# A change to a kernel

A Trainium2 kernel in raw Bass. Each change is traced through the code before it is run; then its result is given, and at the end why.

## The inputs

From the reference program:

~~~python
D_MODEL = 2048
BATCH = 1
SEQ = 256
DEPTH = 1
MEM_LEN = 256
EPS = 1e-6
D_FF = 5504
MLA_HEADS = 8
MLA_NOPE = 128
MLA_ROPE = 64
MLA_QK = MLA_NOPE + MLA_ROPE
MLA_V = 128
MLA_Q_RANK = 512
MLA_KV_RANK = 256
ROPE_BASE = 10000.0
Q_BLOCK = 128
HG_HEADS = 8
HG_DK = 128
HG_DV = 128
HG_CHUNK = 64
MLA_WIDTH = MLA_HEADS * MLA_V
HG_WIDTH = HG_HEADS * HG_DV
MIX_WIDTH = MLA_WIDTH + HG_WIDTH
HG_KW = HG_HEADS * HG_DK
IN_SIZES = (MLA_Q_RANK, MLA_KV_RANK, MLA_ROPE, HG_KW, HG_KW, HG_WIDTH, HG_WIDTH)
IN_COLS = int(sum(IN_SIZES))
IN_SPLITS = [int(v) for v in np.cumsum(IN_SIZES)[:-1]]
MEM_HEADS = 4
MEM_HD = 128
MEM_WIDTH = MEM_HEADS * MEM_HD
kernel_name = "hymba_mla_hgrn2_macaron_layer"
~~~

## The kernel

This version passes the check below. Parts that the changes do not touch are left out, as marked.

~~~python
from contextlib import ExitStack
import numpy as np
import concourse.bass as bass
from concourse import mybir
F32 = mybir.dt.float32
F32R = mybir.dt.float32r
I32 = mybir.dt.int32
U8 = mybir.dt.uint8
ALU = mybir.AluOpType
ACT = mybir.ActivationFunctionType
AX = mybir.AxisListType.X
P = 128
NW = 512
RAW = 4
SPLIT = 2
EPS = 1e-6
RH = 32
HALF = P // 2
LEVELS = 8
TWO_PI = 2 * np.pi
PI_1 = 6.28125
PI_2 = float(np.float32(round((TWO_PI - PI_1) * 2 ** 20) / 2 ** 20))
PI_3 = TWO_PI - PI_1 - PI_2
ROUND = 1.5 * 2 ** 23
class Done:
    def __init__(self, eng, sem):
        self.eng, self.sem, self.n = eng, sem, 0
    def __call__(self, ins):
        ins.then_inc(self.sem, 1)
        self.n += 1
    def wait(self):
        if self.n:
            self.eng.wait_ge(self.sem, self.n)
def down_tiles(tiles):
    return [min(4, tiles - k) for k in range(0, tiles, 4)]
def halves(tiles, width):
    n = (tiles + 1) // 2 * width
    return (0, n), (n, tiles * width)
def over(ap, n):
    return ap.unsqueeze(2).broadcast_to([ap.shape[0], ap.shape[1], n])
def under(ap, n):
    return ap.unsqueeze(1).broadcast_to([ap.shape[0], n, ap.shape[1]])
def uppers(ap, level):
    return ap.rearrange("p (n u m) -> p n u m", u=2, m=2 ** (level - 1))[:, :, 1, :]
def layer(nc, a, out):
    SEQ, D = a["x"].shape[1:]
    MEM = a["mem"].shape[1]
    FF = a["ffn1_w_gate"].shape[2]
    TT, MT = SEQ // P, MEM // P
    KD, DB = D // P, D // NW
    FT, FA = FF // P, 24
    HALVES = ((0, FA), (FA, FT - FA))
    ROPE = 2 * RH
    QR = a["mla_q_a_norm"].shape[1] // P
    KR = a["mla_kv_a_norm"].shape[1] // P
    QK = a["mla_q_norm"].shape[1]
    AH = a["mla_w_q_up"].shape[2] // QK
    HG = a["hg_lb_logits"].shape[1] // P
    HH = HG // 2
    XH = a["xattn_w_o"].shape[1] // P
    SCALE, X_SCALE = float(QK) ** -0.5, float(P) ** -0.5
    ctx = ExitStack()
    with ctx:
        def sb(name, shape, dt=F32):
            return ctx.enter_context(nc.sbuf_tensor(name, shape, dt))
        def sem(name):
            return ctx.enter_context(nc.semaphore(name))
        x = sb("x_res", [P, TT, D])
        raw = sb("w_raw", [P, RAW, 4 * NW])
        w_hi = sb("w_hi", [P, SPLIT, 4 * NW], F32R)
        w_lo = sb("w_lo", [P, SPLIT, 4 * NW], F32R)
# ... lines 72 to 89 left out
        KB = 1024
# ... lines 91 to 93 left out
        def at(name, kb, shape, dt=F32):
            n = 4
            for v in shape[1:]:
                n *= v
            assert kb * KB + n <= slab_bytes, name
            return nc.alloc_sbuf_tensor_at(name, shape, dt, offset=base + int(kb * KB))
# ... lines 100 to 123 left out
        AT = at("AT", A0 + 24, [P, HG, 3, P])
        V = at("V", A0 + 36, [P, TT, HG * P])
        G = at("G", A0 + 44, [P, TT, HG * P])
# ... lines 127 to 153 left out
        acc = ctx.enter_context(nc.psum_tensor("acc", [P, 2, TT, NW], F32))
        tr = ctx.enter_context(nc.psum_tensor("tr", [P, 2, NW], F32))
        small = ctx.enter_context(nc.psum_tensor("small", [P, 2, NW], F32))
        loaded = [sem(f"raw_loaded{s}") for s in range(RAW)]
        hi_done = sem("hi_done")
        lo_done = sem("lo_done")
        slot_used = sem("slot_used")
# ... lines 161 to 176 left out
        def ev(name):
            if name not in named:
                named[name] = sem(name)
            return named[name]
        GAIN_ROWS = [("mem_norm", KD), ("ffn1_norm", KD), ("mix_norm", KD), ("xattn_norm", KD), ("ffn2_norm", KD),
# ... lines 182 to 187 left out
        NORMS = {"mem": (MT, D), "x1": (TT, D), "memk": (MT * XH, P), "x2": (TT, D), "cq": (TT, QR * P), "ckv": (TT, KR * P),
# ... lines 189 to 194 left out
        KPE = c
        def cols(t, name, i=0, n=None):
            c = at_col[name] + i
            return t[:, c:c + (NORMS[name][0] if n is None else n)]
        slots, blocks, groups, splits, fills = {}, {}, {}, {}, {}
        count = {}
        def number(table, name, n=1):
            table[name] = count.get(id(table), 0)
            count[id(table)] = table[name] + n
        def number_ffn(f):
            for h in range(2):
                pairs = -(-HALVES[h][1] // 4)
                number(slots, (f, "up", h), 8 * pairs)
                number(blocks, (f, "up", h), 2 * pairs)
                number(groups, (f, "up", h), pairs)
                number(splits, (f, "up", h), pairs)
                number(slots, (f, "down", h), len(down_tiles(HALVES[h][1])) * DB)
                number(blocks, (f, "down", h), DB)
                if h == 1 and f == 1:
                    number(groups, (f, "down", h), DB)
                    number(splits, (f, "down", h), DB)
        MIX = ["hf0", "hq0", "cq", "ckv", "hi0", "hf1", "hq1", "hg0", "hi1", "hg1"]
        STEPS = LEVELS + 1
# ... lines 218 to 262 left out
        M = slots["mix"]
        FILL_ORDER = ([0, 1, 2, 4], [3, 5, 6, 7])
        ENTRY = {"x2": ((1, "down", 1), "mix_norm"), "x3": ("x_out", "xattn_norm"), "x4": ("x_o", "ffn2_norm")}
        LAST_BLOCK = {"x2": blocks[1, "down", 1] + DB - 1, "x3": blocks["w_out"] + DB - 1, "x4": blocks["w_o"] + DB - 1}
        FACTOR = {"x2": 0.5, "x3": 1.0, "x4": 1.0}
        MIX_WIDTH = {n: NW for n in MIX}
# ... lines 269 to 273 left out
                starts[f"{n}{h}"] = q0 + (2 * i + h) * NW
        block = ctx.enter_context(nc.Block())
        @block.sync
        def _(sp):
            def load(c, rep, src, tiles, width):
                if c >= RAW:
                    sp.wait_ge(lo_done, c + rep - RAW + 1)
                dst = raw[:, c % RAW, 0:tiles * width].rearrange("p (k n) -> p k n", k=tiles)
                sp.dma_start(dst, src).then_inc(loaded[c % RAW], 16)
            def rows_of(w, k0, tiles, cols):
                return w[k0 * P:(k0 + tiles) * P, cols].rearrange("(k p) n -> p k n", p=P)
            def load_ffn(f):
                wg, wu, wd = (a[f"ffn{f}_w_{n}"][0] for n in ("gate", "up", "down"))
                for h, (f0, tiles) in enumerate(HALVES):
                    c0, full = slots[f, "up", h], tiles // 4
                    def pair(c, rep, cols, width):
                        for b, w in enumerate((wg, wu)):
                            for s in range(4):
                                load(c + 4 * b + s, rep, rows_of(w, 4 * s, 4, cols), 4, width)
# ... lines 293 to 310 left out
            def load_first():
                for k in range(4):
                    sp.dma_start(raw[:, 0, k * NW:(k + 1) * NW], wg[k * P:(k + 1) * P, 0:NW]).then_inc(first_in[k], 16)
                for s in range(1, 4):
                    load(s, 0, rows_of(wg, 4 * s, 4, slice(0, NW)), 4, NW)
                for s in range(2):
                    load(4 + s, 0, rows_of(wu, 4 * s, 4, slice(0, NW)), 4, NW)
                for t in range(TT):
                    sp.dma_start(x[:, t, :], a["x"][0, t * P:(t + 1) * P, :]).then_inc(x_in, 16)
                for s in range(2, 4):
                    load(4 + s, 0, rows_of(wu, 4 * s, 4, slice(0, NW)), 4, NW)
                sp.dma_start(ident[:], a["ident"]).then_inc(ident_in, 16)
                load_constants()
            def load_memT():
                for b in range(2):
                    sp.wait_ge(tr_ready[b], groups["cat_mla"] + 2)
                sp.dma_start(memT[:], a["mem_turned"]).then_inc(memT_in, 16)
            def load_constants():
                sp.dma_start(mem_nat[:], a["mem"][0].rearrange("(t p) n -> p t n", p=P)).then_inc(mem_in, 16)
                sp.dma_start(mask_i[:], a["level_mask"]).then_inc(const_in, 16)
                sp.dma_start(causal[:], a["causal"]).then_inc(const_in, 16)
                sp.dma_start(freq[:], a["freq"]).then_inc(const_in, 16)
                with nc.allow_non_contiguous_dma(reason="one position for each partition"):
                    for t in range(TT):
                        sp.dma_start(pos_i[:, t:t + 1], a["positions"][0, t * P:(t + 1) * P].rearrange("(p o) -> p o", o=1)).then_inc(const_in, 16)
                for n, name in enumerate(("mla_q_norm", "mla_k_norm")):
                    sp.dma_start(pe_gain[:, n, :], a[name][0:1, P:QK].broadcast_to([P, ROPE])).then_inc(const_in, 16)
            load_ffn(1)
            for b, n in enumerate(MIX):
# ... lines 340 to 357 left out
            for j in range(DB):
                B = blocks[2, "down", 1] + j
                sp.wait_ge(acc_taken[B % 2], B // 2 + 1)
                sp.dma_start(out[0].rearrange("(t p) n -> p t n", p=P)[:, :, j * NW:(j + 1) * NW],
                             x[:, :, j * NW:(j + 1) * NW]).then_inc(out_done, 16)
            sp.wait_ge(out_done, 16 * DB)
        @block.gpsimd
        def _(pool):
            done = Done(pool, pool_done)
            def norm(name, factor=None):
                n, width = NORMS[name]
                pool.wait_ge(ev("sums_" + name), 1)
                done(nc.gpsimd.tensor_scalar(cols(rsq, name), cols(sums, name), 1.0 / width, EPS, ALU.mult, ALU.add))
                done.wait()
                ins = nc.gpsimd.tensor_tensor(cols(rsq, name), cols(rsq, name), half[:, 0:n], ALU.pow)
                if factor is not None:
                    done(ins)
                    done.wait()
                    ins = nc.gpsimd.tensor_scalar(cols(rsq, name), cols(rsq, name), factor, None, ALU.mult)
                ins.then_inc(ev("rsq_" + name), 1)
            def complement(h):
                pool.wait_ge(ev("forget"), h + 1)
                if h:
                    pool.wait_ge(small_ready[1], STEPS)
                nc.gpsimd.tensor_scalar(kxT[:], bT[:], -1.0, 1.0, ALU.mult, ALU.add).then_inc(ev("complement"), 1)
            def differences(k):
# ... lines 384 to 394 left out
                nc.gpsimd.tensor_tensor(w[:, :, 1, :], b[:, :, 1, :], mid, ALU.subtract)
                nc.gpsimd.tensor_tensor(w[:, :, 0, :], mid, b[:, :, 0, :], ALU.subtract).then_inc(ev("differences"), 1)
            done(nc.gpsimd.memset(half[:], -0.5))
            done.wait()
# ... lines 399 to 434 left out
        @block.scalar
        def _(act):
            done = Done(act, act_done)
            flat_stage = stage[:].rearrange("p a b -> p (a b)")
            def hi(c, rep, tiles, width):
                act.wait_ge(loaded[c % RAW], 16 * (c // RAW + (c % RAW > 0)) + rep * (16 // RAW))
                if c >= SPLIT:
                    act.wait_ge(slot_used, c + rep - SPLIT + 1)
                for n0, n1 in halves(tiles, width):
                    nc.scalar.activation(w_hi[:, c % SPLIT, n0:n1], raw[:, c % RAW, n0:n1], ACT.Copy).then_inc(hi_done, 1)
            def turned_hi(dst, tile0, g, rep, gain=None, tiles=4, same=False):
                for b in range(2):
                    m0, n = b * -(-tiles // 2), (-(-tiles // 2), tiles // 2)[b]
                    act.wait_ge(tr_ready[b], g + rep + 1)
                    if gain is None or same:
                        ins = nc.scalar.activation(dst[:, bass.ds(tile0 + m0, n), :], tr[:, b, 0:n * SEQ].rearrange("p (k t) -> p k t", k=n),
                                                   ACT.Copy, scale=1.0 if gain is None else gains[:, gain:gain + 1])
                    else:
                        for m in range(n):
                            k = tile0 + m0 + m
                            ins = nc.scalar.activation(dst[:, k, :], tr[:, b, m * SEQ:(m + 1) * SEQ], ACT.Copy,
                                                       scale=gains[:, gain + k:gain + k + 1])
                    ins.then_inc(t_hi, 1)
            def turned(dst, tile0, g, gain=None):
                for b in range(2):
                    act.wait_ge(tr_ready[b], g + 1)
                    ins = nc.scalar.activation(dst[:, tile0 + 2 * b:tile0 + 2 * b + 2, :], tr[:, b, :].rearrange("p (k t) -> p k t", k=2),
                                               ACT.Copy, scale=1.0 if gain is None else gains[:, gain:gain + 1])
                    ins.then_inc(tr_taken[b], 1)
            def square_sums(name, src):
                for t in range(src.shape[1]):
                    done.wait()
                    junk = flat_stage[:, 0:src.shape[2]] if name != "mem" else src[:, t, :]
                    ins = nc.scalar.activation(junk, src[:, t, :], ACT.Square, accum_out=cols(sums, name, t, 1))
                    if t == 0:
                        done(ins)
                ins.then_inc(ev("sums_" + name), 1)
                act.wait_ge(ev("sums_" + name), 1)
            def take(B, c_end, dst, func, scale, width=NW):
                act.wait_ge(slot_used, c_end)
                for t in range(TT):
                    ins = nc.scalar.activation(dst(t), acc[:, B % 2, t, 0:width], func, scale=scale[:, t:t + 1])
                ins.then_inc(acc_taken[B % 2], 1)
            def entry(name, s):
                key, gain = ENTRY[name]
                if s == 2:
                    turned_hi(hT_hi, 4 * (DB - 1), groups[key] + DB - 1, 0, gain=col[gain])
                if s == 3:
                    B = LAST_BLOCK[name]
                    act.wait_ge(acc_taken[B % 2], B // 2 + 1)
                    square_sums(name, x)
            def ffn(f, name):
                for h, (f0, tiles) in enumerate(HALVES):
                    c0, b0, g0 = slots[f, "up", h], blocks[f, "up", h], groups[f, "up", h]
                    full = tiles // 4
                    def pair(i, k, width=NW):
# ... lines 491 to 504 left out
                            square_sums("x1", x)
                            hi(c + 7, rep, 4, width)
                        if prev:
                            act.wait_ge(acc_taken[(b0 + 1) % 2], (b0 + 1) // 2 + k + i)
                        elif h == 0:
                            act.wait_ge(ev("rsq_" + name), 1)
                        act.wait_ge(slot_used, c + rep + 4)
                        for t in range(TT):
                            ins = nc.scalar.activation(gate[:, t, 0:width], acc[:, b0 % 2, t, 0:width], ACT.Silu, scale=cols(rsq, name, t, 1))
                        ins.then_inc(acc_taken[b0 % 2], 1)
                        if not first:
                            hi(c + 6, rep, 4, width)
                            hi(c + 7, rep, 4, width)
# ... lines 518 to 538 left out
            def first_slots(s):
                for k in range(4):
                    if s == 0:
                        act.wait_ge(xT_in[k], 16)
                        x_turned(k)
                        act.wait_ge(first_in[k], 16)
                        nc.scalar.activation(w_hi[:, 0, k * NW:(k + 1) * NW], raw[:, 0, k * NW:(k + 1) * NW], ACT.Copy).then_inc(first_hi, 1)
                    else:
                        act.wait_ge(xT_in[3 + s], 16)
# ... lines 548 to 553 left out
            def x_turned(k):
                nc.scalar.activation(hT_hi[:, k, :], xT[:, k, :], ACT.Copy,
                                     scale=gains[:, col["ffn1_norm"] + k:col["ffn1_norm"] + k + 1]).then_inc(x_hi, 1)
            def mem_turned(q):
                act.wait_ge(memT_in, 16)
                for c in range(4 * q, 4 * q + 4):
                    nc.scalar.activation(mT_hi[:, c, :], memT[:, c, :], ACT.Copy,
                                         scale=gains[:, col["mem_norm"] + c:col["mem_norm"] + c + 1]).then_inc(m_hi, 1)
            def bound_and_angles():
                act.wait_ge(ev("lb_shifted"), 1)
                nc.scalar.activation(lbt[:, 3:5, :], lbt[:, 1:3, :], ACT.Exp).then_inc(ev("lb_exp"), 1)
                act.wait_ge(ev("angles"), 1)
                nc.scalar.activation(cs[:].rearrange("p k t f -> p k (t f)"), rest[:], ACT.Sin).then_inc(ev("cos_sin"), 1)
# ... lines 567 to 624 left out
            def take_keys(b):
                if b == 0:
                    act.wait_ge(ev("rsq_ckv"), 1)
                take(blocks["kv_up"] + 2 * b, slots["kv_up"] + b + 1, lambda t: kv_nat[:, t, 2 * b * NW:(2 * b + 1) * NW],
                     ACT.Copy, cols(rsq, "ckv"))
            def head_squares(name, src, width, signal):
                for t in range(TT):
                    for h in range(AH):
                        if h % 4 == 0:
                            done.wait()
                        done(nc.scalar.activation(flat_stage[:, h % 4 * width:(h % 4 + 1) * width], src(t, h), ACT.Square,
                                                  accum_out=cols(sums, name, t * AH + h, 1)))
                done.wait()
                act.sem_inc(signal, 1)
            def query_squares():
                B = blocks["q_up"] + 2
                act.wait_ge(acc_taken[B % 2], B // 2 + 1)
                act.wait_ge(ev("first_half_summed"), 1)
                head_squares("q", lambda t, h: q_nat[:, t, h * QK:(h + 1) * QK], QK, ev("sums_q"))
            def key_squares():
                for B in (blocks["kv_up"] + 2, blocks["kv_up"] + 3):
                    act.wait_ge(acc_taken[B % 2], B // 2 + 1)
                head_squares("k", lambda t, h: kv_nat[:, t, h * 2 * P:h * 2 * P + P], P, ev("squares_k"))
# ... lines 648 to 657 left out
            W, M_ = slots["w_out_hg"], slots["w_out"]
# ... lines 659 to 678 left out
            def exps(p):
                act.wait_ge(ev("shifts"), p + 1)
                for b, keys in enumerate((SEQ, P)):
                    for n in range(2):
                        c, i = (p % 2) * 1024 + 2 * SEQ * b + n * keys, 2 * b + n
                        ins = nc.scalar.activation(flat_stage[:, c:c + keys], flat_stage[:, c:c + keys], ACT.Exp, scale=SCALE,
                                                   bias=smax[:, p, i:i + 1], accum_out=ssum[:, p, i:i + 1])
                ins.then_inc(ev("exps"), 1)
            def prob_turned(p):
                g = groups["prob"] + p
                for b in range(2):
                    n = (4, 2)[b] * P
                    act.wait_ge(tr_ready[b], g + 1)
                    nc.scalar.activation(probT[:, p % 2, 4 * P * b:4 * P * b + n], tr[:, b, 0:n], ACT.Copy).then_inc(tr_taken[b], 1)
            exps(0)
            hi(W + 6, 0, 4, NW)
# ... lines 695 to 721 left out
            for s in range(4):
                hi(slots["xq"] + s, 0, 4, NW)
                if s == 1:
                    take(blocks["mem_k"], slots["mem_k"] + 4, lambda t: memk_nat[:, t, :], ACT.Copy, cols(rsq, "mem"))
            hi(slots["mem_v"], 0, 4, NW)
            act.wait_ge(ev("rsq_x3"), 1)
            act.wait_ge(slot_used, slots["xq"] + 4)
            for t in range(TT):
                if t:
                    act.wait_ge(ev("xq_raw"), t)
                nc.scalar.activation(nat[:, t, :], acc[:, blocks["xq"] % 2, t, :], ACT.Square, scale=cols(rsq, "x3", t, 1)).then_inc(ev("xq_squared"), 1)
            hi(slots["mem_v"] + 1, 0, 4, NW)
            turned(memkT, 0, groups["memk"], gain=col["xattn_k_norm"])
# ... lines 735 to 750 left out
            def x_prob_turned(p):
                for t in range(TT):
                    act.wait_ge(tr_ready[t], groups["x_prob"] + p + 1)
                    nc.scalar.activation(x_probT[:, p, t, :], tr[:, t, :], ACT.Copy).then_inc(tr_taken[t], 1)
            x_exps(0)
            hi(slots["w_o"], 0, 4, NW)
# ... lines 757 to 769 left out
        @block.vector
        def _(dve):
            done = Done(dve, dve_done)
            v = nc.vector
            flat_stage = stage[:].rearrange("p a b -> p (a b)")
            def lo(c, rep, tiles, width):
                for i, (n0, n1) in enumerate(halves(tiles, width)):
                    dve.wait_ge(hi_done, 2 * (c + rep) + i + 1)
                    ins = v.tensor_tensor(w_lo[:, c % SPLIT, n0:n1], raw[:, c % RAW, n0:n1],
                                          w_hi[:, c % SPLIT, n0:n1].bitcast(F32), ALU.subtract)
                ins.then_inc(lo_done, 1)
            def turned_lo(dst_hi, dst, tile0, g, rep, h, hrep, gain=None, tiles=4, same=False):
                for b in range(2):
                    m0, n = b * -(-tiles // 2), (-(-tiles // 2), tiles // 2)[b]
                    dve.wait_ge(t_hi, 2 * h + b + 1 + 2 * hrep)
                    at_, src = bass.ds(tile0 + m0, n), tr[:, b, 0:n * SEQ].rearrange("p (k t) -> p k t", k=n)
                    if gain is None:
                        ins = v.tensor_tensor(dst[:, at_, :], src, dst_hi[:, at_, :].bitcast(F32), ALU.subtract)
                    elif same:
                        ins = v.scalar_tensor_tensor(dst[:, at_, :], src, gains[:, gain:gain + 1], dst_hi[:, at_, :].bitcast(F32),
                                                     ALU.mult, ALU.subtract)
                    else:
                        for m in range(n):
                            k = tile0 + m0 + m
                            ins = v.scalar_tensor_tensor(dst[:, k, :], src[:, m, :], gains[:, gain + k:gain + k + 1],
                                                         dst_hi[:, k, :].bitcast(F32), ALU.mult, ALU.subtract)
                    ins.then_inc(tr_taken[b], 1)
            def add_block(B, c_end, j, factor):
                dve.wait_ge(slot_used, c_end)
                for t in range(TT):
                    ins = v.scalar_tensor_tensor(x[:, t, j * NW:(j + 1) * NW], acc[:, B % 2, t, :], factor,
                                                 x[:, t, j * NW:(j + 1) * NW], ALU.mult, ALU.add)
                ins.then_inc(acc_taken[B % 2], 1)
            def entry(name, s, c):
                key, gain = ENTRY[name]
                if s == 1:
                    add_block(LAST_BLOCK[name], c, DB - 1, FACTOR[name])
                if s == 2:
                    turned_lo(hT_hi, hT_lo, 4 * (DB - 1), groups[key] + DB - 1, 0, splits[key] + DB - 1, 0, gain=col[gain])
            def ffn(f, name):
                for h, (f0, tiles) in enumerate(HALVES):
                    c0, b0, g0, h0 = slots[f, "up", h], blocks[f, "up", h], groups[f, "up", h], splits[f, "up", h]
                    full = tiles // 4
                    def up(i, k, width):
                        B = b0 + 1
                        dve.wait_ge(slot_used, c0 + 8 * k + 8 + 8 * i)
                        dve.wait_ge(acc_taken[b0 % 2], b0 // 2 + k + 1 + i)
                        for t in range(TT):
                            ins = v.scalar_tensor_tensor(nat[:, t, 0:width], acc[:, B % 2, t, 0:width], cols(rsq, name, t, 1),
                                                         gate[:, t, 0:width], ALU.mult, ALU.mult)
                        ins.then_inc(acc_taken[B % 2], 1)
                    def pair(i, k, width=NW):
# ... lines 822 to 861 left out
            def first_slots(s):
                for k in range(4):
                    x_turned(4 * s + k)
                    if s == 0:
                        dve.wait_ge(first_hi, k + 1)
                        v.tensor_tensor(w_lo[:, 0, k * NW:(k + 1) * NW], raw[:, 0, k * NW:(k + 1) * NW],
                                        w_hi[:, 0, k * NW:(k + 1) * NW].bitcast(F32), ALU.subtract).then_inc(first_lo, 1)
                if s == 0:
                    dve.wait_ge(first_lo, 4)
                    dve.sem_inc(lo_done, 1)
                else:
                    lo(s, 0, 4, NW)
            def x_turned(k):
                c = col["ffn1_norm"] + k
                dve.wait_ge(x_hi, k + 1)
                v.scalar_tensor_tensor(hT_lo[:, k, :], xT[:, k, :], gains[:, c:c + 1], hT_hi[:, k, :].bitcast(F32),
                                       ALU.mult, ALU.subtract).then_inc(x_lo, 1)
            def mem_turned(q):
                for c in range(4 * q, 4 * q + 4):
                    g = col["mem_norm"] + c
                    dve.wait_ge(m_hi, c + 1)
                    v.scalar_tensor_tensor(mT_lo[:, c, :], memT[:, c, :], gains[:, g:g + 1], mT_hi[:, c, :].bitcast(F32),
                                           ALU.mult, ALU.subtract).then_inc(m_lo, 1)
            def memory_keys(s):
                k = memk_nat[:].rearrange("p t (h c) -> p (t h) c", h=XH)
                sq = memk[:].rearrange("p t (h c) -> p (t h) c", h=XH)
                if s == 2:
                    dve.wait_ge(acc_taken[blocks["mem_k"] % 2], blocks["mem_k"] // 2 + 1)
                    done(v.tensor_tensor(sq, k, k, ALU.mult))
                    done.wait()
                    v.tensor_reduce(cols(sums, "memk"), sq, AX, ALU.add).then_inc(ev("sums_memk"), 1)
                if s == 3:
                    dve.wait_ge(ev("rsq_memk"), 1)
                    dve.wait_ge(ev("sums_memk"), 1)
                    v.tensor_tensor(sq, k, over(cols(rsq, "memk"), P), ALU.mult).then_inc(ev("memk"), 1)
            def angles():
                L = gains[:, col["hg_lb_logits"]:col["hg_lb_logits"] + 2 * HG].rearrange("p (l h) -> p l h", l=2)
                done(v.tensor_tensor(lbt[:, 0, :], L[:, 0, :], L[:, 1, :], ALU.max))
                done.wait()
                v.tensor_tensor(lbt[:, 1:3, :], L, under(lbt[:, 0, :], 2), ALU.subtract).then_inc(ev("lb_shifted"), 1)
                dve.wait_ge(const_in, 16 * (3 + TT + 2))
                done(v.tensor_copy(level_mask[:], mask_i[:]))
# ... lines 904 to 919 left out
                done.wait()
                v.tensor_scalar(rest[:], rest[:], 3.1415925, -3.1415925, ALU.min, ALU.max).then_inc(ev("angles"), 1)
            def lower_bound():
                dve.wait_ge(ev("lb_exp"), 1)
                done(v.tensor_tensor(lbt[:, 5, :], lbt[:, 3, :], lbt[:, 4, :], ALU.add))
                done.wait()
                done(v.reciprocal(lbt[:, 0, :], lbt[:, 5, :]))
                done.wait()
                done(v.tensor_tensor(bound[:, 0, :], lbt[:, 3, :], lbt[:, 0, :], ALU.mult))
                done.wait()
                done(v.tensor_scalar(bound[:, 1, :], bound[:, 0, :], -1.0, 1.0, ALU.mult, ALU.add))
            dve.wait_ge(gains_in, 16)
            ffn(1, "x1")
            def step_products(k):
                h, l = divmod(k, STEPS)
                if l == 0:
                    return
                m = 2 ** (l - 1)
                w = wave[:, k % 2, :].rearrange("p (n u m) -> p n u m", u=2, m=m)
                dve.wait_ge(ev("decays"), h * (STEPS - 1) + l)
                for u, src in ((1, qxT), (0, kxT)):
                    s = src[:].rearrange("p h t -> p (h t)").rearrange("p (n u m) -> p n u m", u=2, m=m)
                    ins = v.tensor_tensor(w[:, :, u, :], w[:, :, u, :], s[:, :, u, :], ALU.mult)
                ins.then_inc(ev("waves"), 1)
# ... lines 944 to 993 left out
                for h in range(2):
                    if m == 42 + 2 * h:
                        recurrence_outputs(h)
            def take_keys(b):
                B = blocks["kv_up"] + 2 * b + 1
                dve.wait_ge(ev("rsq_ckv"), 1)
                dve.wait_ge(slot_used, slots["kv_up"] + b + 1)
                for t in range(TT):
                    ins = v.tensor_scalar(kv_nat[:, t, (2 * b + 1) * NW:(2 * b + 2) * NW], acc[:, B % 2, t, :], cols(rsq, "ckv", t, 1), None, ALU.mult)
                ins.then_inc(acc_taken[B % 2], 1)
            kpe = ckv_nat[:, :, KR * P:KR * P + ROPE]
            def rotary_keys():
                B = blocks["mix"] + MIX.index("ckv")
# ... lines 1007 to 1022 left out
            def recurrence_outputs(h):
                for t in range(TT):
                    cols_h = slice(h * NW, (h + 1) * NW)
                    dve.wait_ge(ev("hg_squares"), 2 * h + t + 1)
                    if h == 0 and t == 0:
                        B = blocks["mix"] + MIX.index("hg1")
                        dve.wait_ge(acc_taken[B % 2], B // 2 + 1)
                    v.tensor_tensor(o_hg[:, t, cols_h], small[:, t, :], G[:, t, cols_h], ALU.mult).then_inc(small_taken[t], 1)
                    done(v.tensor_reduce(cols(sums, "hg", t * HG + h * HH, HH), stage[:, 2 * h + t, :].rearrange("p (h c) -> p h c", h=HH), AX, ALU.add))
                done.wait()
                dve.sem_inc(ev(("first_half_summed", "sums_hg")[h]), 1)
# ... lines 1034 to 1050 left out
            W, M_ = slots["w_out_hg"], slots["w_out"]
            def add_recurrence(j):
                add_block(blocks["w_out_hg"] + j, W + 2 * j + 2, j, 1.0)
# ... lines 1054 to 1091 left out
            KEYS = (SEQ, P)
            def parts(p):
                base_ = (p % 2) * 1024
                return [flat_stage[:, base_ + 2 * SEQ * b:base_ + 2 * SEQ * b + 2 * KEYS[b]].rearrange("p (h k) -> p h k", h=2) for b in range(2)]
            score_fill, out_fill = FILL_ORDER
            def shift(p):
                if p >= 2:
                    dve.wait_ge(tr_ready[1], groups["prob"] + p - 1)
                for b, s in enumerate(parts(p)):
                    dve.wait_ge(small_ready[b], fills["mla"] + score_fill[p] + 1)
                    v.tensor_tensor(s, small[:, b, 0:2 * KEYS[b]].rearrange("p (h k) -> p h k", h=2), under(causal[:, SEQ - KEYS[b]:SEQ], 2),
                                    ALU.add).then_inc(small_taken[b], 1)
                for b, s in enumerate(parts(p)):
                    dve.wait_ge(small_taken[b], fills["mla"] + score_fill[p] + 1)
                    done(v.tensor_reduce(smax[:, p, 2 * b:2 * b + 2], s, AX, ALU.max))
                done.wait()
                v.tensor_scalar(smax[:, p, :], smax[:, p, :], -SCALE, None, ALU.mult).then_inc(ev("shifts"), 1)
            def outputs(p):
                dve.wait_ge(ev("exps"), p + 1)
                done(v.reciprocal(srec[:, p, :], ssum[:, p, :]))
                done.wait()
                for b in range(2):
                    dve.wait_ge(small_ready[b], fills["mla"] + out_fill[p] + 1)
                    v.tensor_tensor(o_mla[:, 1 - b, 2 * p * P:2 * (p + 1) * P].rearrange("p (h c) -> p h c", h=2),
                                    small[:, b, 0:2 * P].rearrange("p (h c) -> p h c", h=2), over(srec[:, p, 2 * b:2 * b + 2], P),
                                    ALU.mult).then_inc(small_taken[b], 1)
                for b in range(2):
                    dve.wait_ge(small_taken[b], fills["mla"] + out_fill[p] + 1)
                dve.sem_inc(ev("o_mla"), 1)
# ... lines 1121 to 1155 left out
                entry("x3", s, slots["mem_k"])
            for s in range(4):
                lo(slots["xq"] + s, 0, 4, NW)
                memory_keys(s)
            lo(slots["mem_v"], 0, 4, NW)
            dve.wait_ge(ev("rsq_x3"), 1)
            dve.wait_ge(slot_used, slots["xq"] + 4)
            for t in reversed(range(TT)):
                if t < TT - 1:
                    dve.wait_ge(ev("xq_squared"), t + 1)
                v.tensor_scalar(gate[:, t, :], acc[:, blocks["xq"] % 2, t, :], cols(rsq, "x3", t, 1), None, ALU.mult).then_inc(ev("xq_raw"), 1)
            for t in range(TT):
                dve.wait_ge(ev("xq_squared"), t + 1)
                done(v.tensor_reduce(cols(sums, "xq", t * XH, XH), nat[:, t, :].rearrange("p (h c) -> p h c", h=XH), AX, ALU.add))
# ... lines 1170 to 1172 left out
            dve.sem_inc(acc_taken[blocks["xq"] % 2], 1)
            lo(slots["mem_v"] + 1, 0, 4, NW)
            def x_shift(p):
                for t in range(TT):
                    c, n = slice(2 * t, 2 * t + 2), t * XH + 2 * p
                    dve.wait_ge(small_ready[t], fills["xattn"] + p + 1)
                    done(v.tensor_reduce(smax[:, p, c], small[:, t, :].rearrange("p (h k) -> p h k", h=2), AX, ALU.max))
                    done.wait()
                    v.scalar_tensor_tensor(smax[:, p, c], smax[:, p, c], -1.0, cols(rsq, "xq", n, 2), ALU.mult, ALU.mult).then_inc(ev("x_shifts"), 1)
            lo(slots["mem_v"] + 2, 0, 4, NW)
            dve.wait_ge(ev("rsq_xq"), 1)
# ... lines 1184 to 1199 left out
            def x_o_lo(j):
                turned_lo(hT_hi, hT_lo, 4 * j, groups["x_o"] + j, 0, splits["x_o"] + j, 0, gain=col["ffn2_norm"])
# ... lines 1202 to 1210 left out
        def _(pe):
            mm = nc.tensor.matmul
            def turn(g, rep, srcs):
                for b in range(2):
                    if g:
                        pe.wait_ge(tr_taken[b], g + rep)
                    for n, s in enumerate(srcs[b]):
                        ins = nc.tensor.transpose(tr[:, b, n * P:(n + 1) * P], s, ident[:])
                    ins.then_inc(tr_ready[b], 1)
            def turn_features(g, rep, part, tiles=4):
                h = -(-tiles // 2)
                turn(g, rep, [[part(m, t) for m in ms for t in range(TT)] for ms in (range(h), range(h, tiles))])
            def of(src, col0=0):
                return lambda m, t: src[:, t, col0 + m * P:col0 + (m + 1) * P]
            def first_piece(kk):
                pe.wait_ge(x_lo, kk + 1)
                pe.wait_ge(first_lo, kk + 1)
            def slot(c, rep, B, lhs_hi, lhs_lo, k0, tiles, width, first, last, off=0, full=None, signal=True, pieces=None):
                if pieces is not first_piece:
                    pe.wait_ge(lo_done, c + rep + 1)
                full = full or width
                for kk in range(tiles):
                    if pieces is not None:
                        pieces(kk)
                    w0 = kk * full + off
                    wh, wl = w_hi[:, c % SPLIT, w0:w0 + width], w_lo[:, c % SPLIT, w0:w0 + width]
                    for t in range(TT):
                        dst = acc[:, B % 2, t, 0:width]
                        xh = lhs_hi[:, k0 + kk, t * P:(t + 1) * P]
                        xl = lhs_lo[:, k0 + kk, t * P:(t + 1) * P]
                        mm(dst, xh, wh, start=first and kk == 0, stop=False)
                        mm(dst, xl, wh, start=False, stop=False)
                        ins = mm(dst, xh, wl, start=False, stop=last and kk == tiles - 1)
                if signal:
                    ins.then_inc(slot_used, 1)
            def free(B, k=0, i=0):
                if B + 2 * k >= 2:
                    pe.wait_ge(acc_taken[B % 2], B // 2 + k + i)
            def stands(B):
                pe.wait_ge(acc_taken[B % 2], B // 2 + 1)
            def split_stands(g):
                for b in range(2):
                    pe.wait_ge(tr_taken[b], g + 1)
            def entry(name, s):
                g = groups[ENTRY[name][0]] + DB - 1
                if s == 1:
                    stands(LAST_BLOCK[name])
                    turn_features(g, 0, of(x, (DB - 1) * NW))
                if s == 2:
                    split_stands(g)
            def fill(f, b):
                if f:
                    pe.wait_ge(small_taken[b], f)
            def ffn(f, name):
                for h, (f0, tiles) in enumerate(HALVES):
                    c0, b0, g0 = slots[f, "up", h], blocks[f, "up", h], groups[f, "up", h]
                    full = tiles // 4
                    def pair(i, k, width=NW):
                        c, rep, prev = c0 + 8 * k, 8 * i, k > 0
                        for b in range(2):
                            B = b0 + b
                            free(B, k, i)
                            for s in range(4):
                                pieces = None
                                if f == 1 and h == 0 and not prev and b == 0:
                                    pe.wait_ge(x_lo, 4 * s + 1 if s == 0 else 4 * s + 4)
                                    pieces = first_piece if s == 0 else None
                                slot(c + 4 * b + s, rep, B, hT_hi, hT_lo, 4 * s, 4, width, s == 0, s == 3, pieces=pieces)
                                if prev and b == 0 and s == 1:
                                    if f == 1 and h == 0:
                                        pe.wait_ge(ident_in, 16)
                                    pe.wait_ge(acc_taken[(b0 + 1) % 2], (b0 + 1) // 2 + k + i)
                                    turn_features(g0 + k - 1, i, of(nat))
                                if not prev and b == 0 and h == 0 and f == 2:
# ... lines 1285 to 1294 left out
                    for j in range(DB):
                        B = bd + j
                        free(B)
                        k = 0
                        for s in range(len(ns)):
# ... lines 1300 to 1303 left out
                            if j == 0 and s == 1:
                                pe.wait_ge(acc_taken[(b0 + 1) % 2], (b0 + 1) // 2 + last + 1)
                                turn_features(g0 + last, 0, of(nat), tiles - 4 * last)
                            if j > 0 and s == 2 and h == 1 and f == 1:
# ... lines 1308 to 1310 left out
            def step(k):
                h, l = divmod(k, STEPS)
                if l == 0:
                    pe.wait_ge(ev("complement"), h + 1)
                    split_stands(groups[f"hq{h}"])
                else:
                    pe.wait_ge(ev("waves"), h * (STEPS - 1) + l)
                w = wave[:, k % 2, :].rearrange("p (h t) -> p h t", h=HH)
                for b in range(2):
                    fill(fills["steps"] + k, b)
                    N = HALF if 0 < l < LEVELS else P
# ... lines 1322 to 1346 left out
            def recurrence_outputs(h):
                f = fills["av"] + h
                B = blocks["mix"] + MIX.index("hi1")
# ... lines 1350 to 1360 left out
            for m in range(40):
                B = blocks["mix"] + m // 4
# ... lines 1363 to 1372 left out
            for b in range(2):
                if b == 0:
                    split_stands(groups["ckv"])
                for n in range(2):
                    B = blocks["kv_up"] + 2 * b + n
# ... lines 1378 to 1380 left out
            def recurrence_slot(k):
                B = blocks["w_out_hg"] + k // 2
                if k % 2 == 0:
                    free(B)
                slot(slots["w_out_hg"] + k, 0, B, catT_hi, catT_lo, 8 + 4 * (k % 2), 4, NW, k % 2 == 0, k % 2 == 1)
# ... lines 1386 to 1404 left out
            def scores(p):
                f = fills["mla"] + score_fill[p]
                for b, (t, keys) in enumerate(((1, SEQ), (0, P))):
                    fill(f, b)
                    for n in range(2):
                        h = 2 * p + n
                        dst = small[:, b, n * keys:(n + 1) * keys]
                        mm(dst, qTn[:, h, t * P:(t + 1) * P], kTn[:, h, 0:keys], start=True, stop=False)
                        ins = mm(dst, qTp[n][:, p, t * P:(t + 1) * P], kTp[:, p, 0:keys], start=False, stop=True)
                    ins.then_inc(small_ready[b], 1)
            def probs(p):
                s = flat_stage[:, (p % 2) * 1024:(p % 2) * 1024 + 6 * P]
                pe.wait_ge(ev("exps"), p + 1)
                turn(groups["prob"] + p, 0, [[s[:, n * P:(n + 1) * P] for n in ns] for ns in (range(4), range(4, 6))])
# ... lines 1419 to 1453 left out
            for j in range(DB):
                B = blocks["w_out"] + j
# ... lines 1456 to 1463 left out
            B = blocks["mem_k"]
# ... lines 1465 to 1469 left out
            B = blocks["xq"]
# ... lines 1471 to 1475 left out
            def values_slot(s):
                B = blocks["mem_v"]
                if s == 0:
                    free(B)
                slot(slots["mem_v"] + s, 0, B, mT_hi, mT_lo, 4 * s, 4, NW, s == 0, s == 3)
            def x_scores(p):
                for t in range(TT):
                    fill(fills["xattn"] + p, t)
                    for n in range(2):
                        ins = mm(small[:, t, n * MEM:(n + 1) * MEM], xqT[:, 2 * p + n, t * P:(t + 1) * P], memkT[:, 2 * p + n, :], start=True, stop=True)
                    ins.then_inc(small_ready[t], 1)
            def x_probs(p):
                pe.wait_ge(ev("x_exps"), p + 1)
                turn(groups["x_prob"] + p, 0, [[stage[:, 2 * p + t, n * P:(n + 1) * P] for n in range(4)] for t in range(TT)])
# ... lines 1490 to 1520 left out
            def xo_split(kk):
                if kk % 2 == 0:
                    pe.wait_ge(tr_taken[kk // 2], groups["xo"] + 1)
            for j in range(DB):
                B = blocks["w_o"] + j
# ... lines 1526 to 1531 left out
_INS = ["x", "mem", "positions", "ffn1_norm", "ffn1_w_gate", "ffn1_w_up", "ffn1_w_down", "mix_norm", "w_in", "mla_q_a_norm", "mla_w_q_up",
# ... lines 1533 to 1535 left out
def constants():
    s, t = np.arange(P)[:, None], np.arange(P)[None, :]
    level_mask = np.zeros((P, LEVELS, P), np.int32)
    for level in range(1, LEVELS):
        m = 2 ** (level - 1)
        level_mask[:, level, :] = (s // (2 * m) == t // (2 * m)) & (s // m % 2 == 0) & (t // m % 2 == 1)
    causal = np.zeros((P, 2 * P), np.float32)
    causal[:, P:] = np.where(t <= s, 0.0, -1e30)
    freq = np.float32(10000.0) ** (-np.arange(RH, dtype=np.float32) / np.float32(RH))
    return {"ident": np.eye(P, dtype=np.float32), "level_mask": level_mask, "causal": causal,
            "freq": np.ascontiguousarray(np.broadcast_to(freq.astype(np.float32), (P, RH)))}
GAINS = ["mem_norm", "ffn1_norm", "mix_norm", "xattn_norm", "ffn2_norm", "mla_out_norm", "hg_lb_logits", "mla_q_a_norm", "mla_kv_a_norm",
         "xattn_q_norm", "xattn_k_norm", "hg_out_norm", "mla_q_norm", "mla_k_norm"]
def laid_out(inputs):
    def turned(a):
        return np.ascontiguousarray(np.asarray(a)[0].T.reshape(-1, P, a.shape[1]).transpose(1, 0, 2))
    def columns(name):
        a = np.asarray(inputs[name])
        return a[:, :a.shape[1] // P * P].reshape(-1, P).T
    kv = np.asarray(inputs["xattn_w_kv"])[0]
    kv = kv.reshape(kv.shape[0], -1, 2, P)
    return {"x_turned": turned(inputs["x"]), "mem_turned": turned(inputs["mem"]),
            "gain_columns": np.ascontiguousarray(np.concatenate([columns(n) for n in GAINS], axis=1)),
            "xattn_w_k": np.ascontiguousarray(kv[:, :, 0, :].reshape(kv.shape[0], -1)),
            "xattn_w_v": np.ascontiguousarray(kv[:, :, 1, :].reshape(kv.shape[0], -1))}
def kernel(**inputs):
# ... lines 1562 to 1568 left out
    for n, v in data.items():
        arrays[f"in_{n}"] = v
        args[n] = nc.dram_tensor(f"in_{n}", v.shape, mybir.dt.from_np(v.dtype), kind="ExternalInput").ap()
    out = nc.dram_tensor("out_0", data["x"].shape, F32, kind="ExternalOutput").ap()
# ... lines 1573 to 1576 left out
~~~

## The check

Each version is built for the chip and then run in the instruction-level simulator with its race detector on. The run must end, and the outputs must be finite and agree with the reference within bounds. A version can fail by a data race, a semaphore race, a deadlock, NaN or inf, wrong values, a read of memory that it has not written, or a refusal by the build. The simulator fills memory that was never written with NaN and refuses most reads of bytes that still belong to an earlier tile.

## Change 1, to the kernel above

~~~diff
--- before.py
+++ after.py
@@ -33,9 +33,15 @@
             self.eng.wait_ge(self.sem, self.n)
 def down_tiles(tiles):
     return [min(4, tiles - k) for k in range(0, tiles, 4)]
-def halves(tiles, width):
-    n = (tiles + 1) // 2 * width
-    return (0, n), (n, tiles * width)
+def spacing(width):
+    return max(width, NW)
+def halves(tiles):
+    n = (tiles + 1) // 2
+    return (0, n), (n, tiles)
+def piece(t, s, k0, k1, width):
+    w = spacing(width)
+    ap = t[:, s, k0 * w:k1 * w]
+    return ap if width == w else ap.rearrange("p (k n) -> p k n", n=w)[:, :, 0:width]
 def over(ap, n):
     return ap.unsqueeze(2).broadcast_to([ap.shape[0], ap.shape[1], n])
 def under(ap, n):
@@ -277,8 +283,8 @@
         def _(sp):
             def load(c, rep, src, tiles, width):
                 if c >= RAW:
-                    sp.wait_ge(lo_done, c + rep - RAW + 1)
-                dst = raw[:, c % RAW, 0:tiles * width].rearrange("p (k n) -> p k n", k=tiles)
+                    sp.wait_ge(lo_done, 2 * (c + rep - RAW + 1))
+                dst = raw[:, c % RAW, 0:tiles * spacing(width)].rearrange("p (k n) -> p k n", k=tiles)[:, :, 0:width]
                 sp.dma_start(dst, src).then_inc(loaded[c % RAW], 16)
             def rows_of(w, k0, tiles, cols):
                 return w[k0 * P:(k0 + tiles) * P, cols].rearrange("(k p) n -> p k n", p=P)
@@ -438,10 +444,10 @@
             flat_stage = stage[:].rearrange("p a b -> p (a b)")
             def hi(c, rep, tiles, width):
                 act.wait_ge(loaded[c % RAW], 16 * (c // RAW + (c % RAW > 0)) + rep * (16 // RAW))
-                if c >= SPLIT:
-                    act.wait_ge(slot_used, c + rep - SPLIT + 1)
-                for n0, n1 in halves(tiles, width):
-                    nc.scalar.activation(w_hi[:, c % SPLIT, n0:n1], raw[:, c % RAW, n0:n1], ACT.Copy).then_inc(hi_done, 1)
+                for i, (k0, k1) in enumerate(halves(tiles)):
+                    if c >= SPLIT:
+                        act.wait_ge(slot_used, 2 * (c + rep - SPLIT) + i + 1)
+                    nc.scalar.activation(piece(w_hi, c % SPLIT, k0, k1, width), piece(raw, c % RAW, k0, k1, width), ACT.Copy).then_inc(hi_done, 1)
             def turned_hi(dst, tile0, g, rep, gain=None, tiles=4, same=False):
                 for b in range(2):
                     m0, n = b * -(-tiles // 2), (-(-tiles // 2), tiles // 2)[b]
@@ -471,7 +477,7 @@
                 ins.then_inc(ev("sums_" + name), 1)
                 act.wait_ge(ev("sums_" + name), 1)
             def take(B, c_end, dst, func, scale, width=NW):
-                act.wait_ge(slot_used, c_end)
+                act.wait_ge(slot_used, 2 * c_end)
                 for t in range(TT):
                     ins = nc.scalar.activation(dst(t), acc[:, B % 2, t, 0:width], func, scale=scale[:, t:t + 1])
                 ins.then_inc(acc_taken[B % 2], 1)
@@ -508,7 +514,7 @@
                             act.wait_ge(acc_taken[(b0 + 1) % 2], (b0 + 1) // 2 + k + i)
                         elif h == 0:
                             act.wait_ge(ev("rsq_" + name), 1)
-                        act.wait_ge(slot_used, c + rep + 4)
+                        act.wait_ge(slot_used, 2 * (c + rep + 4))
                         for t in range(TT):
                             ins = nc.scalar.activation(gate[:, t, 0:width], acc[:, b0 % 2, t, 0:width], ACT.Silu, scale=cols(rsq, name, t, 1))
                         ins.then_inc(acc_taken[b0 % 2], 1)
@@ -725,7 +731,7 @@
                     take(blocks["mem_k"], slots["mem_k"] + 4, lambda t: memk_nat[:, t, :], ACT.Copy, cols(rsq, "mem"))
             hi(slots["mem_v"], 0, 4, NW)
             act.wait_ge(ev("rsq_x3"), 1)
-            act.wait_ge(slot_used, slots["xq"] + 4)
+            act.wait_ge(slot_used, 2 * (slots["xq"] + 4))
             for t in range(TT):
                 if t:
                     act.wait_ge(ev("xq_raw"), t)
@@ -773,11 +779,10 @@
             v = nc.vector
             flat_stage = stage[:].rearrange("p a b -> p (a b)")
             def lo(c, rep, tiles, width):
-                for i, (n0, n1) in enumerate(halves(tiles, width)):
+                for i, (k0, k1) in enumerate(halves(tiles)):
                     dve.wait_ge(hi_done, 2 * (c + rep) + i + 1)
-                    ins = v.tensor_tensor(w_lo[:, c % SPLIT, n0:n1], raw[:, c % RAW, n0:n1],
-                                          w_hi[:, c % SPLIT, n0:n1].bitcast(F32), ALU.subtract)
-                ins.then_inc(lo_done, 1)
+                    v.tensor_tensor(piece(w_lo, c % SPLIT, k0, k1, width), piece(raw, c % RAW, k0, k1, width),
+                                    piece(w_hi, c % SPLIT, k0, k1, width).bitcast(F32), ALU.subtract).then_inc(lo_done, 1)
             def turned_lo(dst_hi, dst, tile0, g, rep, h, hrep, gain=None, tiles=4, same=False):
                 for b in range(2):
                     m0, n = b * -(-tiles // 2), (-(-tiles // 2), tiles // 2)[b]
@@ -795,7 +800,7 @@
                                                          dst_hi[:, k, :].bitcast(F32), ALU.mult, ALU.subtract)
                     ins.then_inc(tr_taken[b], 1)
             def add_block(B, c_end, j, factor):
-                dve.wait_ge(slot_used, c_end)
+                dve.wait_ge(slot_used, 2 * c_end)
                 for t in range(TT):
                     ins = v.scalar_tensor_tensor(x[:, t, j * NW:(j + 1) * NW], acc[:, B % 2, t, :], factor,
                                                  x[:, t, j * NW:(j + 1) * NW], ALU.mult, ALU.add)
@@ -812,7 +817,7 @@
                     full = tiles // 4
                     def up(i, k, width):
                         B = b0 + 1
-                        dve.wait_ge(slot_used, c0 + 8 * k + 8 + 8 * i)
+                        dve.wait_ge(slot_used, 2 * (c0 + 8 * k + 8 + 8 * i))
                         dve.wait_ge(acc_taken[b0 % 2], b0 // 2 + k + 1 + i)
                         for t in range(TT):
                             ins = v.scalar_tensor_tensor(nat[:, t, 0:width], acc[:, B % 2, t, 0:width], cols(rsq, name, t, 1),
@@ -868,7 +873,7 @@
                                         w_hi[:, 0, k * NW:(k + 1) * NW].bitcast(F32), ALU.subtract).then_inc(first_lo, 1)
                 if s == 0:
                     dve.wait_ge(first_lo, 4)
-                    dve.sem_inc(lo_done, 1)
+                    dve.sem_inc(lo_done, 2)
                 else:
                     lo(s, 0, 4, NW)
             def x_turned(k):
@@ -997,7 +1002,7 @@
             def take_keys(b):
                 B = blocks["kv_up"] + 2 * b + 1
                 dve.wait_ge(ev("rsq_ckv"), 1)
-                dve.wait_ge(slot_used, slots["kv_up"] + b + 1)
+                dve.wait_ge(slot_used, 2 * (slots["kv_up"] + b + 1))
                 for t in range(TT):
                     ins = v.tensor_scalar(kv_nat[:, t, (2 * b + 1) * NW:(2 * b + 2) * NW], acc[:, B % 2, t, :], cols(rsq, "ckv", t, 1), None, ALU.mult)
                 ins.then_inc(acc_taken[B % 2], 1)
@@ -1159,7 +1164,7 @@
                 memory_keys(s)
             lo(slots["mem_v"], 0, 4, NW)
             dve.wait_ge(ev("rsq_x3"), 1)
-            dve.wait_ge(slot_used, slots["xq"] + 4)
+            dve.wait_ge(slot_used, 2 * (slots["xq"] + 4))
             for t in reversed(range(TT)):
                 if t < TT - 1:
                     dve.wait_ge(ev("xq_squared"), t + 1)
@@ -1226,10 +1231,11 @@
                 pe.wait_ge(x_lo, kk + 1)
                 pe.wait_ge(first_lo, kk + 1)
             def slot(c, rep, B, lhs_hi, lhs_lo, k0, tiles, width, first, last, off=0, full=None, signal=True, pieces=None):
-                if pieces is not first_piece:
-                    pe.wait_ge(lo_done, c + rep + 1)
-                full = full or width
+                full = full or spacing(width)
+                mid = (tiles + 1) // 2
                 for kk in range(tiles):
+                    if pieces is not first_piece and kk in (0, mid):
+                        pe.wait_ge(lo_done, 2 * (c + rep) + (kk == mid) + 1)
                     if pieces is not None:
                         pieces(kk)
                     w0 = kk * full + off
@@ -1241,8 +1247,8 @@
                         mm(dst, xh, wh, start=first and kk == 0, stop=False)
                         mm(dst, xl, wh, start=False, stop=False)
                         ins = mm(dst, xh, wl, start=False, stop=last and kk == tiles - 1)
-                if signal:
-                    ins.then_inc(slot_used, 1)
+                    if signal and kk in (mid - 1, tiles - 1):
+                        ins.then_inc(slot_used, 1)
             def free(B, k=0, i=0):
                 if B + 2 * k >= 2:
                     pe.wait_ge(acc_taken[B % 2], B // 2 + k + i)
~~~

### Trace

1. The diff, in order.
   - `halves(tiles)` now returns tile indices. `spacing(width)` is at least 512. `piece` gives a 2D or strided 3D view of `raw`, `w_hi`, `w_lo`.
   - `load`: its `lo_done` wait is doubled, and `dst` uses the wider pitch.
   - `hi`: the `slot_used` wait is made per half.
   - `take`, the Silu gate, both `xq` takes, `add_block`, `up`, `take_keys`: `slot_used` thresholds doubled.
   - `lo`: increments `lo_done` for each half.
   - Vector `first_slots`: `sem_inc(lo_done, 2)`.
   - `slot`: waits on `lo_done` at kk 0 and `mid`, signals `slot_used` at `mid - 1` and `tiles - 1`, and its default pitch is `spacing(width)`.

2. Do the new views stay inside a slot? A row is 4*NW = 2048 elements.
   - Four tiles at width 512: pitch 512, end 2048.
   - The FFN tail: 43 - 24 = 19 tiles, so the last pair has 3 feature tiles, width 384. Its weight slots hold 4 row tiles: 4*512 = 2048, exactly full.
   - The `ckv` columns, 256 + 64 = 320: pitch 512, end 2048.
   - `kv_up`: KR = 2 tiles; `take_keys` splits each slot's output into two 512 blocks, so width is 1024, pitch 1024, end 2048.
   All in bounds for these shapes.

3. Are the strided operands legal and consistently shaped? For width 384, half 0 is `t[:, s, 0:1024]`, viewed as [128, 2, 512] and cut to [128, 2, 384]. Activation input and output have this shape, as do the three `tensor_tensor` operands. Partitions stay in dim 0 and the last step is one. `bitcast(F32)` keeps a 4-byte element. The DMA destination is [128, 4, 384] with contiguous runs, matching its source. The gap columns 384..511 are neither written nor read: `w0 = kk * 512`, length 384. No unwritten byte is reached.

4. Does every slot give exactly two increments of each semaphore?
   - tiles 4: halves (0,2),(2,4); mid 2; waits at kk 0 and 2; signals at kk 1 and 3.
   - tiles 3 (`down_tiles(19)` = 4,4,4,4,3): halves (0,2),(2,3); mid 2; signals at 1 and 2; waits at 0 and 2.
   - tiles 2: halves (0,1),(1,2); mid 1; signals at 0 and 1; waits at 0 and 1.
   A one-tile slot would signal once and have an empty half. `down_tiles(24)` gives only fours, `down_tiles(19)` ends at three, and QR is 4, so no printed count yields it.

5. Values on the first slots. Slot 0 is split by pieces; Vector waits `first_lo >= 4` and adds 2. `lo(1)` brings `lo_done` to 3 and 4. TensorE on slot 0 skips `lo_done` because `pieces is first_piece`, waiting on `first_lo` per kk. Slot 1 waits for 2*1 + 0 + 1 = 3 at kk 0, and 4 at kk 2. `load(4)` into raw 0 waits for 2*(4-4+1) = 2: both halves of slot 0 consumed. `load(5)` waits for 4. Is an immediate increment of 2 a problem? It is a sequencer `sem_inc` after a completed wait, with no earlier Vector increment of this semaphore, so value 2 can only mean slot 0. The Trainium skill's overview says compute semaphores step by 1, which concerns completion increments of instructions; this is an explicit add. A small doubt about the builder remains, no printed line against it.

6. Is `w_hi` overwritten too soon? `hi(2)`, half 0, waits `slot_used >= 1`: slot 0's kk 1 last matmul. It writes columns 0..1023 of split slot 0, exactly kk 0 and 1. Half 1 waits for 2. The Trainium skill's TensorE page says matmuls start and complete in program order, so one increment on the last matmul of the half covers all earlier ones. `lo(2)` half 0 waits `hi_done >= 5`, given after that wait, so `w_lo` follows by the chain.

7. Do halves of unlike slots meet at the same column? With old packing, width 384 would put the boundary at 768 against 1024, so a 512-wide successor's half 0 would reach into live columns. The new pitch puts it at 2*512 = 1024; the 3-tile slot also breaks at 1024; a 2 by 1024 slot breaks at 1*1024. Equal everywhere, so a half-signal frees precisely the half the next occupant writes.

8. `kv_up` is read twice per slot, n = 0 and 1. The call lines are left out, but one count per slot (`slots["kv_up"] + b + 1`) means only one of the two can signal. If the second does, its kk 0 increment follows the whole first pass and its own read of columns 512..1023, so columns 0..1023 are finished. Both takers wait for 2*(slot + 1), after both passes.

9. A middle trip and the dynamic index: pair k=1, i=0, c = 8. `hi(8)` waits for 13 and 14, released by slot 6's two signals; TensorE's slot 8 waits for 17 and 18, given by the second pair of its own `lo`. With rep = 8*i every term is 2*(c + rep) plus a constant. In `hi` the name `i` is local, so it does not shadow the pair's index in `rep`, passed in beforehand. `(kk == mid)` adds 0 or 1 as an integer. The Silu gate waits for 2*(8 + 4) = 24, slot 11's last signal; `up` waits for 2*16 = 32, slot 15's.

10. Late values. `add_block` for `w_out_hg` j waits for 2*(W + 2j + 2): both slots of the block done. The two `xq` waits take 2*(slots + 4). Every printed `slot_used` and `lo_done` threshold is converted. `hi_done` was already two per slot and is still so. Waits in the omitted parts of `mixer`, `rotary_keys`, `step_take` and `pair` cannot be checked.

11. Could the finer order deadlock or lose an implied order? `hi` half 0 now needs less than before, half 1 the same; TensorE waits for `lo_done` no earlier value than it needs, and later in its stream. After `hi(c)` ACT still knows slot c-2 is complete, so later writes such as `turned_hi` keep that cover. Vector work issued before `lo(c)` still precedes its first increment on a strict FIFO engine. `xo_split` waits inside the kk loop, after the half wait; ACT and Vector turn groups do not depend on that slot's second half. No cycle appears.

12. Weighing. The riskiest new access is the early rewrite of half a `w_hi`/`w_lo` slot while TensorE reads the other half; `slot_used` at `2 * (c + rep - SPLIT) + i + 1` together with the common 1024 boundary from `spacing` closes it. What stays open is an unseen unconverted wait, which would give an early read of `acc`, and the explicit add of 2. The forecast is a pass.

Verdict before the run: it passes the check (chance of passing: 85 in 100).

### Result

The version passed the check. It also gave the right result on a Trainium2 chip.

## Why change 1 passed

A near version failed with a data race:

~~~text
RaceCondition: Single-core race (core 0)
WRITE(w_hi) without proper synchronization with prior op READ(w_hi) which is DVE instruction #309, but this WRITE is only synchronized with DVE instructions through #308.
Prior Instruction I-3691 : DVE TensorTensor wait:S[hi_done]>=222 out=[dt.float32r@w_lo_set+768:[[4096, 128], [1, 768]]] in=[dt.float32@w_raw_set+4864:[[8192, 128], [1, 768]], dt.float32@w_hi_set+768:[[4096, 128], [1, 768]]] op=AluOpType.subtract  update:S[lo_done]++1
[cut]
~~~

From that version to this one:

~~~diff
--- before.py
+++ after.py
@@ -34,7 +34,13 @@
 def down_tiles(tiles):
     return [min(4, tiles - k) for k in range(0, tiles, 4)]
-def halves(tiles, width):
-    n = (tiles + 1) // 2 * width
-    return (0, n), (n, tiles * width)
+def spacing(width):
+    return max(width, NW)
+def halves(tiles):
+    n = (tiles + 1) // 2
+    return (0, n), (n, tiles)
+def piece(t, s, k0, k1, width):
+    w = spacing(width)
+    ap = t[:, s, k0 * w:k1 * w]
+    return ap if width == w else ap.rearrange("p (k n) -> p k n", n=w)[:, :, 0:width]
 def over(ap, n):
     return ap.unsqueeze(2).broadcast_to([ap.shape[0], ap.shape[1], n])
@@ -279,5 +285,5 @@
                 if c >= RAW:
                     sp.wait_ge(lo_done, 2 * (c + rep - RAW + 1))
-                dst = raw[:, c % RAW, 0:tiles * width].rearrange("p (k n) -> p k n", k=tiles)
+                dst = raw[:, c % RAW, 0:tiles * spacing(width)].rearrange("p (k n) -> p k n", k=tiles)[:, :, 0:width]
                 sp.dma_start(dst, src).then_inc(loaded[c % RAW], 16)
             def rows_of(w, k0, tiles, cols):
@@ -439,8 +445,8 @@
             def hi(c, rep, tiles, width):
                 act.wait_ge(loaded[c % RAW], 16 * (c // RAW + (c % RAW > 0)) + rep * (16 // RAW))
-                for i, (n0, n1) in enumerate(halves(tiles, width)):
+                for i, (k0, k1) in enumerate(halves(tiles)):
                     if c >= SPLIT:
                         act.wait_ge(slot_used, 2 * (c + rep - SPLIT) + i + 1)
-                    nc.scalar.activation(w_hi[:, c % SPLIT, n0:n1], raw[:, c % RAW, n0:n1], ACT.Copy).then_inc(hi_done, 1)
+                    nc.scalar.activation(piece(w_hi, c % SPLIT, k0, k1, width), piece(raw, c % RAW, k0, k1, width), ACT.Copy).then_inc(hi_done, 1)
             def turned_hi(dst, tile0, g, rep, gain=None, tiles=4, same=False):
                 for b in range(2):
@@ -774,8 +780,8 @@
             flat_stage = stage[:].rearrange("p a b -> p (a b)")
             def lo(c, rep, tiles, width):
-                for i, (n0, n1) in enumerate(halves(tiles, width)):
+                for i, (k0, k1) in enumerate(halves(tiles)):
                     dve.wait_ge(hi_done, 2 * (c + rep) + i + 1)
-                    v.tensor_tensor(w_lo[:, c % SPLIT, n0:n1], raw[:, c % RAW, n0:n1],
-                                          w_hi[:, c % SPLIT, n0:n1].bitcast(F32), ALU.subtract).then_inc(lo_done, 1)
+                    v.tensor_tensor(piece(w_lo, c % SPLIT, k0, k1, width), piece(raw, c % RAW, k0, k1, width),
+                                    piece(w_hi, c % SPLIT, k0, k1, width).bitcast(F32), ALU.subtract).then_inc(lo_done, 1)
             def turned_lo(dst_hi, dst, tile0, g, rep, h, hrep, gain=None, tiles=4, same=False):
                 for b in range(2):
@@ -1226,5 +1232,5 @@
                 pe.wait_ge(first_lo, kk + 1)
             def slot(c, rep, B, lhs_hi, lhs_lo, k0, tiles, width, first, last, off=0, full=None, signal=True, pieces=None):
-                full = full or width
+                full = full or spacing(width)
                 mid = (tiles + 1) // 2
                 for kk in range(tiles):
~~~

The easiest break was where slots of different widths share one `w_hi` buffer. Waits are now per half, so `slot_used` for half 0 must free every column that the next occupant's half 0 writes.

In the near version `halves(tiles, width)` packed columns. The message's read has `hi_done>=222` = 2*110 + 1 + 1: half 1 of slot 110. Its columns are 768 to 1535, four tiles of width 384. Counting up, down and up slots of FFN 1 (48 + 24 + 40) puts slot 110 in the narrow tail pair and slot 112 at the first 512-wide down slot.

The cut message does not name the writer. It is likely `hi(112)` half 0: columns 0 to 1023, after `slot_used` reaches 2*110 + 1 = 221. That signal implies only the first `lo` half of slot 110. Columns 768 to 1023 overlap the second, unordered read, matching "only synchronized with DVE instructions through #308".

Here `return max(width, NW)` keeps a pitch of 512, so half 0 of slot 110 also ends at 1024, and `load`, `hi`, `lo` and `slot` share it. The rule comes from the code's waits, and the message confirms it: the half that a signal frees must cover the half rewritten.

The trace in hindsight. Step 7 decided it: "would put the boundary at 768 against 1024", which is the near version's fault; the race the message shows is against the Vector read in `lo`, while steps 6 and 12 argue mostly from TensorE's reads. TensorE's per-half `lo_done` wait covers that read too. The values in steps 5, 6 and 9 (2, 4, 5, 13, 14, 17, 18, 24, 32) recount correctly. Steps 2 and 8 infer the `kv_up` width of 1024 and its single signal from left-out calls, and step 10 leaves unseen waits open. The pass settles for this run the `sem_inc` of 2 and the unseen waits.

To carry over. When a whole-buffer release is split into per-part releases, check that the part boundaries fall at the same offset for every shape that shares the buffer, at each change of width, and for every engine that reads it.
